# A change to a kernel

A Trainium2 kernel in Tile for eight cores. Each change is traced through the code before it is run; then its result is given, and at the end why.

## The inputs

From the reference program:

~~~python
D_MODEL = 1024
BATCH = 1
SEQ = 512
DEPTH = 2
D_MIX = D_MODEL
D_A = D_MIX // 2
N_HEADS_A = 8
HEAD_DIM_A = D_A // N_HEADS_A
CHUNK = 128
D_B = D_MIX - D_A
N_GROUPS_B = 8
HYENA_ORDER = 2
N_PROJ_B = HYENA_ORDER + 1
SHORT_K = 3
IN_COLS = 2 * D_A + N_PROJ_B * D_B
FILTER_EMB = 33
FILTER_BANDS = (FILTER_EMB - 1) // 2
FILTER_WIDTH = 64
FILTER_OUT_SCALE = 0.1
DECAY_TARGET = 1e-2
FAST_DECAY_PCT = 0.3
SLOW_DECAY_PCT = 1.5
MAX_DECAY = math.log(DECAY_TARGET) / FAST_DECAY_PCT
MIN_DECAY = math.log(DECAY_TARGET) / SLOW_DECAY_PCT
D_FF = 2816
HALF_STEP = 0.5
RMS_EPS = 1e-6
LN_EPS = 1e-5
kernel_name = 'hybrid_gmlp_hyena_macaron_encoder'
_drawn_inputs = setup_float32
def setup_float32(seed: int = 0) -> dict:
    key = jax.random.key(0)
    ks = iter(jax.random.split(key, 40))
    def nrm(shape, scale):
        return jax.random.normal(next(ks), shape, jnp.float32) * scale
    def gain(shape):
        return 1.0 + nrm(shape, 0.05)
    L = DEPTH
    return {
        'x': nrm((BATCH, SEQ, D_MODEL), 1.0),
        'ffn1_pre_g': gain((L, D_MODEL)),
        'ffn1_w_gate': nrm((L, D_MODEL, D_FF), D_MODEL ** -0.5),
        'ffn1_w_up': nrm((L, D_MODEL, D_FF), D_MODEL ** -0.5),
        'ffn1_w_down': nrm((L, D_FF, D_MODEL), D_FF ** -0.5),
        'ffn1_post_g': gain((L, D_MODEL)),
        'mix_pre_g': gain((L, D_MODEL)),
        'mix_w_in': nrm((L, D_MODEL, IN_COLS), D_MODEL ** -0.5),
        'gmlp_ln_g': gain((L, D_A)),
        'gmlp_ln_b': nrm((L, D_A), 0.02),
        'gmlp_w_s': nrm((L, N_HEADS_A, CHUNK, CHUNK), CHUNK ** -0.5),
        'gmlp_b_s': gain((L, N_HEADS_A, CHUNK)),
        'hy_conv_w': nrm((L, SHORT_K, N_PROJ_B * D_B), SHORT_K ** -0.5),
        'hy_conv_b': nrm((L, N_PROJ_B * D_B), 0.02),
        'hy_filt_w1': nrm((L, FILTER_EMB, FILTER_WIDTH), FILTER_EMB ** -0.5),
        'hy_filt_b1': nrm((L, FILTER_WIDTH), 0.1),
        'hy_filt_w2': nrm((L, FILTER_WIDTH, FILTER_WIDTH), FILTER_WIDTH ** -0.5),
        'hy_filt_b2': nrm((L, FILTER_WIDTH), 0.1),
        'hy_filt_w3': nrm((L, FILTER_WIDTH, FILTER_WIDTH), FILTER_WIDTH ** -0.5),
        'hy_filt_b3': nrm((L, FILTER_WIDTH), 0.1),
        'hy_filt_freq': gain((L, FILTER_WIDTH)),
        'hy_filt_w_out': nrm((L, FILTER_WIDTH, HYENA_ORDER * 2 * D_B), FILTER_OUT_SCALE * FILTER_WIDTH ** -0.5),
        'hy_skip': nrm((L, HYENA_ORDER, D_B), 0.5),
        'mix_w_out': nrm((L, D_MIX, D_MODEL), D_MIX ** -0.5),
        'mix_post_g': gain((L, D_MODEL)),
        'ffn2_pre_g': gain((L, D_MODEL)),
        'ffn2_w_gate': nrm((L, D_MODEL, D_FF), D_MODEL ** -0.5),
        'ffn2_w_up': nrm((L, D_MODEL, D_FF), D_MODEL ** -0.5),
        'ffn2_w_down': nrm((L, D_FF, D_MODEL), D_FF ** -0.5),
        'ffn2_post_g': gain((L, D_MODEL)),
    }
def setup_float32(seed=0):
    import zlib
    import numpy as np
    out = dict(_drawn_inputs(seed))
    spreads = {}
    factors = {'gmlp_ln_b': 4.33}
    for name, (base, spread) in spreads.items():
        noise = np.random.default_rng([zlib.crc32(name.encode()), seed]).standard_normal(out[name].shape)
        drawn = base * np.exp(spread * noise) if base else spread * noise
        out[name] = __import__('jax').numpy.asarray(drawn.astype(out[name].dtype))
    for name, factor in factors.items():
        out[name] = (out[name] * factor).astype(out[name].dtype)
    return out
def setup_inputs():
    return {k: jnp.asarray(v).astype(jnp.bfloat16) for k, v in setup_float32(0).items()}
~~~

## The kernel

This version passes the check below. Parts that the changes do not touch are left out, as marked.

~~~python
import math
import ml_dtypes
import numpy as np
import concourse.bass as bass
from concourse import mybir
BF = mybir.dt.bfloat16
F32 = mybir.dt.float32
ALU = mybir.AluOpType
ACTF = mybir.ActivationFunctionType
AX = mybir.AxisListType
GROUPS = [list(range(8))]
ALL8 = ("core_a", "core_b", "hbm")
L = 2
KM = [128, 128, 96]
TWO_PI = 2.0 * math.pi
MAGIC = 1.5 * 2.0**23
def input_shard_spec():
    col = (None, None, ALL8)
    return {
        "ffn1_w_gate": col, "ffn1_w_up": col, "ffn1_w_down": (None, ALL8, None),
        "ffn2_w_gate": col, "ffn2_w_up": col, "ffn2_w_down": (None, ALL8, None),
        "gmlp_ln_g": (None, ALL8), "gmlp_ln_b": (None, ALL8),
        "gmlp_w_s": (None, ALL8, None, None), "gmlp_b_s": (None, ALL8, None),
        "hy_skip": (None, None, ALL8),
    }
# ... lines 26 to 50 left out
def kq(j):
    return (j % 4) * 2 + j // 4
def weave(gen, points, hooks=None, finish=True):
    hooks = {} if hooks is None else hooks
    for i, p in enumerate(points):
        f = (lambda: next(gen, None)) if i + 1 < len(points) or not finish else (lambda: run(gen))
        hooks.setdefault(p, []).append(f)
    return hooks
def run(gen):
    for _ in gen:
        pass
class K:
    def __init__(self, tc, ins, outs):
        self.tc, self.nc, self.ins, self.out = tc, tc.nc, ins, outs[0]
        self.gates = {}
    def dep(self, later, earlier):
        self.tc.add_manual_dep(
            later.ins, earlier.ins.name,
            mybir.DependencyInfo(mybir.DependencyClass.Sync, mybir.DependencyReason.DATA),
            reason="pace",
        )
    def mm_tile(self, shape, dt=F32):
        return self.ps.tile(shape, dt, tag="mm", bufs=4, name="mmps")
    def warm(self, n, tag="wm"):
        ps = self.ps.tile([128, 512], F32, tag=tag, bufs=4 if tag == "mm" else 1, name="wm")
        for _ in range(n):
            self.nc.tensor.matmul(ps[:], lhsT=self.zeros[:, 0:128], rhs=self.zeros[:], start=True, stop=True)
    def load(self, dst, src, after=None):
        d = self.nc.sync.dma_start(out=dst, in_=src)
        if after is not None:
            self.dep(d, after)
        return d
    def table(self, func):
        t = self.sm.tile([128, 1], F32, tag="tab", bufs=1, name="tab")
        self.nc.scalar.activation(out=t[:], in_=self.mhalf, func=func, scale=-1.0)
    def ffn_weights(self, pre, l):
        p = self.wp
        wg = p.tile([128, 8, 352], BF, name=f"{pre}g{l}")
        wu = p.tile([128, 8, 352], BF, name=f"{pre}u{l}")
        wd = p.tile([128, 3, 1024], BF, name=f"{pre}d{l}")
        return wg, wu, wd
    def load_gu(self, pre, l, w, after=None, half=None, pieces=None):
        pieces = range(4) if half is None and pieces is None else pieces if half is None else (2 * half, 2 * half + 1)
        for i in pieces:
            k = i // 2 * 4
            dst, nm = ((w[0], "_w_gate"), (w[1], "_w_up"))[i % 2]
            src = self.ins[pre + nm][l].rearrange("(k p) n -> p k n", p=128)
            self.load(dst[:, k:k + 4, :], src[:, k:k + 4], after)
    def load_dn(self, pre, l, w, after=None):
        src = self.ins[pre + "_w_down"][l]
        self.load(w[2][:, 0:2, :], src[0:256, :].rearrange("(k p) n -> p k n", p=128), after)
        self.load(w[2][0:96, 2, :], src[256:352, :], after)
    def load_win(self, l, after=None):
        src = self.ins["mix_w_in"][l].rearrange("(k p) (b c) -> b p k c", p=128, c=512)
        for i, b in enumerate((2, 3, 0, 4, 1)):
            self.load(self.win[l][:, :, i], src[b][:, :, bass.ds(self.pid * 64, 64)], after)
    def load_wout(self, l, after=None):
        src = self.ins["mix_w_out"][l]
        self.load(self.wout[l][0:64, :], src[bass.ds(self.pid * 64, 64), :], after)
        self.load(self.wout[l][64:128, :], src[bass.ds(self.pid * 64 + 512, 64), :], after)
    def rsqrt(self, v, tag):
        r = self.sm.tile([128, 1], F32, tag=tag, bufs=2, name=tag)
        self.nc.gpsimd.tensor_tensor(out=r[:], in0=v, in1=self.mhalf, op=ALU.pow)
        return r
    def scaled(self, x, r2):
        h = self.sm.tile([128, 256], BF, tag="h", bufs=2, name="h")
        self.nc.vector.tensor_scalar(out=h[:], in0=x[:], scalar1=r2[:], scalar2=None, op0=ALU.mult)
        return h
    def send_h(self, half, h, pre_idx):
        nc, tc = self.nc, self.tc
        tp = [self.ps.tile([128, 128], BF, tag="bt", bufs=2, name="tp") for _ in range(2)]
        for u in range(2):
            nc.tensor.transpose(tp[u][:], h[:, u * 128:(u + 1) * 128], self.ident)
        hT = [self.sm.tile([128, 32, 4], BF, tag=f"hT{u}", bufs=2, name="hT") for u in range(2)]
        ev = self.ev[half]
        with tc.collective(replica_groups=GROUPS, shared_outs=[e[:] for e in ev], sems=2, stream=f"ag{half}") as cc:
            for u in range(2):
                g = self.cv[:, pre_idx * 8:(pre_idx + 1) * 8].rearrange("d (q u) -> d u q", u=2)[:, u, :]
                ev_done = nc.vector.tensor_tensor(
                    out=hT[u][:].rearrange("d x q -> d q x"), in0=tp[u][:].rearrange("d (q x) -> d q x", q=4),
                    in1=g.unsqueeze(2).broadcast_to([128, 4, 32]), op=ALU.mult,
                )
# ... lines 133 to 137 left out
    def norm_local(self, half):
        nc = self.nc
        xt, h0 = self.xt[half], self.h0[half]
        p = self.sm.tile([128, 2, 2], F32, tag="np", bufs=2, name="np")
        dg, tail = [], []
        def inv(t):
            v = self.sm.tile([128, 1], F32, tag=f"nv{t}", bufs=1, name="nv")
            nc.scalar.activation(out=v[:], in_=p[:, t, 0:1], func=ACTF.Sqrt, bias=p[:, t, 1:2])
            return v
        for t in range(2):
            for c in range(2):
                xs = xt[:, t, c * 512:(c + 1) * 512]
                acc = p[:, t, c:c + 1]
                if c == 1:
                    junk = self.sm.tile([128, 512], F32, tag="fa", bufs=1, name="fa")
                    nc.vector.scalar_tensor_tensor(out=junk[:], in0=xs, scalar=1.0 / 1024, in1=xs, op0=ALU.mult,
                                                   op1=ALU.mult, accum_out=acc)
                else:
                    junk = self.sm.tile([128, 512], BF, tag="junkN", bufs=2, name="junkN")
# ... lines 157 to 162 left out
        for t in range(2 * half):
            v = self.sm.tile([128, 1], F32, tag="nv", bufs=2, name="nv")
# ... lines 165 to 168 left out
        for t in range(2):
            d = self.sm.tile([128, 128], BF, tag="nd", bufs=2, name="nd")
# ... lines 171 to 198 left out
    def own_norm(self):
        nc = self.nc
        st = self.sm.tile([128, 2], F32, tag="st0", bufs=1, name="st0")
        for half in range(2):
            nc.vector.tensor_copy(self.x[half][:], self.xb[half][:])
        yield
        for half in range(2):
            junk = self.sm.tile([128, 256], BF, tag="junkA2", bufs=2, name="junkA2")
            nc.scalar.activation(out=junk[:], in_=self.xb[half][:], func=ACTF.Square, accum_out=st[:, half:half + 1])
        yield
        pm = self.ps.tile([128, 4], F32, tag="bt", bufs=2, name="pm")
        nc.tensor.matmul(pm[:, 0:2], lhsT=self.blk, rhs=st[:], start=True, stop=True)
        for half in range(2):
            nc.vector.tensor_scalar(out=self.msx[half][:], in0=pm[:, half:half + 1], scalar1=1e-6, scalar2=None, op0=ALU.add)
    def exchange(self, half, part):
        tc = self.tc
        rv = self.rv[half]
        with tc.collective(replica_groups=GROUPS, shared_outs=[r[:] for r in rv], sems=2, stream=f"rs{half}") as cc:
            for c in range(2):
                n = cc.remote_dma_broadcast_einops(
                    rv[c][:], part[c][:].rearrange("p q t n -> p (q t) n"), remote_sem=cc.sems[c],
                    rearrange="R (S p) f n -> S (f p) R n")
            for c in range(2):
                cc.wait_inc(cc.sems[c], n, acquire=[rv[c][:]])
    def sum_pe(self, rv, tag):
        s = self.mm_tile([128, 128]) if tag == "mm" else self.ps.tile([128, 128], F32, tag="bs", bufs=1, name="s")
        for r in range(8):
            self.summed = self.nc.tensor.matmul(s[:], lhsT=self.ident, rhs=rv[:, r, :], start=(r == 0), stop=(r == 7))
        return s
    def boundary(self, half, kind, l, pre_idx, fast=False, defer=False, late=True, root=False, table=None):
# ... lines 229 to 232 left out
        sx = self.sm.tile([128, 2, 2], F32, tag="sx", bufs=2, name="sx")
        sg = self.sm.tile([128, 256], F32, tag="sg", bufs=2, name="sg")
        junk = lambda t, dt: self.sm.tile([128, 128], dt, tag=t, bufs=2, name=t)
        cs = [slice(0, 128), slice(128, 256)]
        def square(c, s):
            nc.scalar.activation(out=junk("junkA", BF)[:], in_=s[:], func=ACTF.Square, accum_out=st[:, c:c + 1])
        def gained(c, s):
            nc.vector.scalar_tensor_tensor(out=sg[:, cs[c]], in0=s[:], scalar=scale, in1=self.post[kind][:, l, cs[c]],
                                           op0=ALU.mult, op1=ALU.mult)
        def cross(c):
            if pre_idx is not None:
                nc.scalar.activation(out=junk("junkA", BF)[:], in_=sg[:, cs[c]], func=ACTF.Square,
                                     accum_out=sx[:, 1, c:c + 1])
                nc.vector.scalar_tensor_tensor(out=junk("junkV", F32)[:], in0=sg[:, cs[c]], scalar=2.0, in1=x[:, cs[c]],
                                               op0=ALU.mult, op1=ALU.mult, accum_out=sx[:, 0, c:c + 1])
# ... lines 248 to 257 left out
        else:
            s0 = self.sm.tile([128, 128], F32, tag="trs", bufs=2, name="trs")
# ... lines 260 to 269 left out
        pm = self.ps.tile([128, 4], F32, tag="bt", bufs=2, name="pm")
        if root:
            for i, c in enumerate((2, 0, 1)):
                nc.tensor.matmul(pm[:, 0:1], lhsT=self.blk, rhs=st[:, c:c + 1], start=(i == 0), stop=(i == 2))
            r = self.sm.tile([128, 1], F32, tag="r1", bufs=2, name="r1")
# ... lines 275 to 278 left out
        else:
            nc.tensor.matmul(pm[:, 0:3], lhsT=self.blk, rhs=st[:], start=True, stop=True)
            v1 = self.sm.tile([128, 1], F32, tag="v1", bufs=2, name="v1")
            nc.vector.tensor_reduce(out=v1[:], in_=pm[:, 0:3], axis=AX.X, op=ALU.add)
            r = self.rsqrt(v1[:], "r1")
        if pre_idx is None:
            if not root:
                yield
            xo = self.sm.tile([128, 256], BF, tag="h", bufs=2, name="xo")
# ... lines 288 to 292 left out
        pm2 = self.ps.tile([128, 4], F32, tag="bt", bufs=2, name="pm2")
        nc.tensor.matmul(pm2[:], lhsT=self.blk, rhs=sx[:].rearrange("p k c -> p (k c)"), start=True, stop=True)
        cx = self.sm.tile([128, 2], F32, tag="cx", bufs=2, name="cx")
# ... lines 296 to 300 left out
        t1 = self.sm.tile([128, 1], F32, tag="t1", bufs=2, name="t1")
        nc.vector.tensor_scalar(out=t1[:], in0=cx[:, 1:2], scalar1=r[:], scalar2=cx[:, 0:1], op0=ALU.mult, op1=ALU.add)
        v2 = self.sm.tile([128, 1], F32, tag="v2", bufs=2, name="v2")
# ... lines 304 to 312 left out
    def send_unscaled(self, half, pre_idx, sg, r, cx):
        nc, tc = self.nc, self.tc
        x = self.x[half]
        h = self.sm.tile([128, 256], BF, tag="h", bufs=2, name="h")
# ... lines 317 to 321 left out
        t1 = self.sm.tile([128, 1], F32, tag="t1", bufs=2, name="t1")
        nc.vector.tensor_scalar(out=t1[:], in0=cx[:, 1:2], scalar1=r[:], scalar2=cx[:, 0:1], op0=ALU.mult, op1=ALU.add)
        v2 = self.sm.tile([128, 1], F32, tag="v2", bufs=2, name="v2")
# ... lines 325 to 327 left out
        d2 = self.sm.tile([32, 32], F32, tag="d2", bufs=2, name="d2")
# ... lines 329 to 333 left out
        mine = self.sm.tile([128, 32], F32, tag="rmine", bufs=2, name="rmine")
        nc.scalar.copy(out=mine[:], in_=pr[:])
        R = self.R
# ... lines 337 to 339 left out
    def send_out(self, half, xo):
        tc, nc = self.tc, self.nc
        ev = self.xt[half][:].rearrange("p t (r n) -> p (t r) n", r=4)
        pieces = [slice(i, i + 32) for i in range(0, 128, 32)]
        with tc.collective(replica_groups=GROUPS, shared_outs=[ev[c] for c in pieces], sems=4, stream=f"ag{half}") as cc:
            for i, c in enumerate(pieces):
                n = cc.remote_dma_broadcast_einops(ev[c], xo[c], remote_sem=cc.sems[i], repeat="R p f -> S p R f")
            for i, c in enumerate(pieces):
                cc.wait_inc(cc.sems[i], n, acquire=[ev[c]])
    def store_out(self, half, after=None):
        nc, ev = self.nc, self.xt[half][:].rearrange("p t (r n) -> p (t r) n", r=4)
        dst = self.out[0, half * 256:(half + 1) * 256, :].rearrange("(r s) (q n) -> q s r n", r=8, q=4)
        for q in range(4):
            eng = nc.sync if q % 2 == 0 or half == 0 else nc.scalar
            d = eng.dma_start(out=dst[q], in_=ev[q * 32:q * 32 + 32])
            if after is not None:
                self.dep(d, after)
    def tok(self, half, j):
        return self.ev[half][j // 4][:].rearrange("p r (x q) -> p (r x) q", q=4)[:, :, j % 4]
    def hview(self, half, j, first):
        src = self.h0[half][:, j, :] if first else self.tok(half, j)
        return src.rearrange("p (r t x) -> p t r x", r=8, t=2)
    def ffn_half(self, w, half, kind, l, hooks, R=None):
# ... lines 363 to 368 left out
        aT = self.sm.tile([128, 3, 256], BF, tag=f"aT{half}", bufs=1, name="aT")
        point = 0
        def at():
            nonlocal point
            self.last = mm
            for f in hooks.get(point, ()):
                f()
            point += 1
        for m in range(3):
            M = KM[m]
            for i, wt in enumerate((wg, wu)):
# ... lines 380 to 387 left out
                if i == 0:
                    sil = self.sm.tile([128, 256], BF, tag="sil", bufs=3, name="sil")
                    pre = ps
                    if R is not None:
                        pre = self.sm.tile([128, 256], F32, tag="gpre", bufs=2, name="gpre")
# ... lines 393 to 402 left out
        def down(ps, k, i, qs):
            K = KM[k]
            nc.tensor.matmul(ps, lhsT=aT[:K, k, (i % 2) * 128:(i % 2) * 128 + 128], rhs=self.cols(wd[:K, k, :], i // 2)[:, qs],
                             start=(k == 0), stop=(k == 2))
# ... lines 407 to 428 left out
    def part_tiles(self, half):
        return [self.sm.tile([128, 4, 2, 128], BF, tag=f"part{half}{c}", bufs=1, name="part") for c in range(2)]
    def cols(self, w, c):
        return w.rearrange("k (q c n) -> k c q n", q=4, c=2)[:, c]
    def put_part(self, part, ps, i, act=(0,)):
        o = part[i // 2][:, :, i % 2, :]
        src = ps[:].rearrange("p (a n) -> p a n", a=4)
        if i in act:
            self.nc.scalar.copy(out=o, in_=src)
        else:
            self.nc.vector.tensor_copy(o, src)
    def in_a(self, l, half):
        nc, w = self.nc, self.win[l]
        ps = self.mm_tile([128, 256])
        for j in range(8):
            nc.tensor.matmul(ps[:], lhsT=w[:, kq(j), 0:2, :],
                             rhs=self.tok(half, j), start=(j == 0), stop=(j == 7))
        nc.vector.tensor_copy(self.p01[:, 1 + half * 256:1 + (half + 1) * 256], ps[:])
    def in_v(self, l, half):
        nc, w = self.nc, self.win[l]
        ps = self.mm_tile([128, 2, 64])
        for t in range(2):
            for j in range(8):
                nc.tensor.matmul(ps[:, t, :], lhsT=self.tok(half, j)[:, t * 128:(t + 1) * 128],
                                 rhs=w[:, kq(j), 4, :], start=(j == 0), stop=(j == 7))
        return ps
    def gelu_v(self, half, ps):
        self.nc.scalar.activation(out=self.vg[half][:], in_=ps[:], func=ACTF.Gelu)
    def stats_v(self, half):
        nc, tc = self.nc, self.tc
        vg = self.vg[half]
        vst = self.sm.tile([128, 4], F32, tag=f"vst{half}", bufs=1, name="vst")
        nc.vector.tensor_reduce(out=vst[:, 0:2], in_=vg[:], axis=AX.X, op=ALU.add)
        sq = self.sm.tile([128, 2, 64], F32, tag="vsq", bufs=2, name="vsq")
        nc.vector.tensor_tensor(out=sq[:], in0=vg[:], in1=vg[:], op=ALU.mult)
        nc.vector.tensor_reduce(out=vst[:, 2:4], in_=sq[:], axis=AX.X, op=ALU.add)
        va = self.vall[half]
        with tc.collective(replica_groups=GROUPS, shared_outs=[va[:]], sems=1, stream=f"st{half}") as cc:
            n = cc.remote_dma_broadcast_einops(va[:], vst[:], remote_sem=cc.sems[0], repeat="R p f -> S p R f")
            cc.wait_inc(cc.sems[0], n, acquire=[va[:]])
    def in_b(self, l, half):
        nc, w = self.nc, self.win[l]
        ps = self.mm_tile([128, 256])
        for j in range(8):
            mm = nc.tensor.matmul(ps[:], lhsT=w[:, kq(j), 2:4, :],
                                  rhs=self.tok(half, j), start=(j == 0), stop=(j == 7))
        nc.scalar.copy(out=self.p2[64:128, 1 + half * 256:1 + (half + 1) * 256], in_=ps[64:128, :])
        nc.scalar.activation(out=self.ug[:, half * 256:(half + 1) * 256], in_=ps[0:64, :], func=ACTF.Gelu)
        self.gates[("in", l, half)] = mm
    def conv01(self, l, lo, hi):
        nc = self.nc
        ps = self.mm_tile([128, hi - lo, 128])
        for n in range(lo, hi):
            for k in range(3):
                nc.tensor.matmul(ps[:, n - lo, :], lhsT=self.p01[:, n * 128 + k:n * 128 + k + 128],
                                 rhs=self.dg[:, l * 3 + k, :], start=(k == 0), stop=(k == 2))
        for c in (slice(0, 64), slice(64, 128)):
            nc.vector.tensor_tensor(out=self.zc[:, lo:hi, c], in0=ps[:, :, c],
                                    in1=self.cb[:, l:l + 1, c].broadcast_to([128, hi - lo, 64]), op=ALU.add)
    def conv2(self, l, half):
        nc = self.nc
        hs = slice(64, 128)
        lo, hi = (0, 255) if half == 0 else (255, 512)
        ps = self.mm_tile([128, 512])
        for k in range(3):
            nc.tensor.matmul(ps[:, 0:hi - lo], lhsT=self.dg[hs, 6 + l * 3 + k, :], rhs=self.p2[hs, lo + k:hi + k],
                             start=(k == 0), stop=(k == 2))
        nc.scalar.activation(out=self.p2c[hs, lo:hi], in_=ps[hs, 0:hi - lo], func=ACTF.Identity,
                             bias=self.cv[hs, 60 + l:61 + l])
    def gmlp_norm(self, half):
        nc = self.nc
        tl = lambda n, w: self.sm.tile([128, w], F32, tag=n, bufs=2, name=n)
# ... lines 501 to 513 left out
        vn = self.sm.tile([128, 2, 64], BF, tag="vn", bufs=2, name="vn")
# ... lines 515 to 518 left out
    def gmlp_mix(self, l, half, vn):
        nc = self.nc
        ps = self.mm_tile([128, 2, 128])
        for t in range(2):
            nc.tensor.matmul(ps[0:64, t, :], lhsT=vn[:, t, :], rhs=self.wsT[:, l, :], start=True, stop=True)
        return ps
    def gmlp_gate(self, l, half, ps):
        nc = self.nc
        tg = self.sm.tile([64, 2, 128], F32, tag="tg", bufs=2, name="tg")
        nc.vector.scalar_tensor_tensor(
            out=tg[:], in0=ps[0:64], scalar=self.cv[0:64, 60 + l:61 + l],
            in1=self.E[:, l, :].unsqueeze(1).broadcast_to([64, 2, 128]), op0=ALU.mult, op1=ALU.add)
        nc.vector.tensor_tensor(out=self.ym_view(half, slice(0, 64)),
                                in0=tg[:].rearrange("p n (r t x) -> p (n r) t x", t=2, x=16),
                                in1=self.ug[:, half * 256:(half + 1) * 256].rearrange("p (r t x) -> p r t x", t=2, x=16),
                                op=ALU.mult)
    def ym_view(self, half, rows):
        return self.ym[rows, half].rearrange("c t (r x) -> c r t x", r=8)
    def spectrum_mul(self, l, o, z, fill=None):
        nc = self.nc
        Us = []
        for g in range(2):
            U = self.mm_tile([128, 2, 2, 64])
# ... lines 542 to 549 left out
        for g in range(2):
            Ub = self.sm.tile([128, 2, 2, 64], BF, tag="hU", bufs=2, name="hU")
# ... lines 552 to 556 left out
        for g in range(2):
            Ub = Ubs[g]
            A = self.sm.tile([128, 2, 2, 64], BF, tag="hA", bufs=2, name="hA")
            B = self.sm.tile([128, 2, 2, 64], BF, tag="hB", bufs=2, name="hB")
            Y = self.sm.tile([128, 2, 2, 64], BF, tag=f"hY{g}", bufs=2, name="hY")
# ... lines 562 to 568 left out
    def hyena1(self, l, fill, late):
# ... lines 570 to 576 left out
        z1 = self.sm.tile([128, 4, 64], BF, tag="z1", bufs=1, name="z1")
# ... lines 578 to 603 left out
    def gate2(self, half, y2):
        c = slice(half * 256, half * 256 + 256)
        self.nc.vector.tensor_tensor(out=self.ym_view(half, slice(64, 128)),
                                     in0=y2[half][64:128, :].rearrange("p (r t x) -> p r t x", t=2, x=16),
                                     in1=self.p2c[64:128, c].rearrange("p (r t x) -> p r t x", t=2, x=16), op=ALU.mult)
    def out_proj(self, l, half):
        nc = self.nc
        part = self.part_tiles(half)
        for i in range(4):
            ps = self.mm_tile([128, 512])
            nc.tensor.matmul(ps[:], lhsT=self.ym[:, half, i % 2, :], rhs=self.cols(self.wout[l][:], i // 2),
                             start=True, stop=True)
            self.put_part(part, ps, i, (0, 2))
        self.exchange(half, part)
    def filters(self):
# ... lines 619 to 621 left out
        for i in range(3):
            ps = self.ps.tile([128, 512], F32, tag="wm", bufs=1, name="fps")
            nc.tensor.matmul(ps[:], lhsT=lhs, rhs=h[:], start=True, stop=True)
            a = self.sm.tile([128, 512], F32, tag="fa", bufs=1, name="fa")
            nc.scalar.activation(out=a[:], in_=ps[:], func=ACTF.Identity, scale=self.fq[:], bias=self.fb[:, i:i + 1])
            yield
            k = self.sm.tile([128, 512], F32, tag="fk", bufs=1, name="fk")
# ... lines 629 to 631 left out
            h = self.sm.tile([128, 512], BF, tag="fh", bufs=2, name="fh")
# ... lines 633 to 637 left out
    def prep_taps(self):
        nc = self.nc
        self.fwp = self.cp.tile([128, 2, 2, 2, 64], BF, name="fwp")
        w = self.fwo[:].rearrange("r (o d) c -> r d o c", d=2)
        for k, j, sign in ((0, 0, 1.0), (0, 1, 1.0), (1, 0, 1.0), (1, 1, -1.0)):
            d = nc.gpsimd.tensor_scalar(out=self.fwp[:, k, j], in0=w[:, k], scalar1=sign, scalar2=None, op0=ALU.mult)
            self.dep(d, self.last)
    def taps(self, l, split=False):
# ... lines 646 to 648 left out
        sd = self.sm.tile([128, 4, 2, 2, 64], BF, tag="fs", bufs=2, name="fs")
        flat = lambda t: t.rearrange("r j o c -> r (j o c)")
        pss = []
        for n2 in range(2):
            ps = self.ps.tile([128, 2, 2, 2, 64], F32, tag="wm", bufs=1, name="tapps") if n2 == 0 or not split else \
# ... lines 654 to 670 left out
    def taps_out(self, l, sd, n2, ps):
# ... lines 672 to 679 left out
        if n2 == 0:
            lag0 = self.sm.tile([1, 2, 64], F32, tag="lag0", bufs=1, name="lag0")
# ... lines 682 to 700 left out
    def setup_first(self, C, w):
        nc, ins = self.nc, self.ins
        cp = self.cp
        self.xt = [cp.tile([128, 2, 1024], BF, name=f"xt{h}") for h in range(2)]
        self.h0 = [cp.tile([128, 8, 256], BF, name=f"h0{h}") for h in range(2)]
        def load_x(half, t):
            r = half * 256 + t * 128
            self.load(self.xt[half][:, t, :], ins["x"][0, r:r + 128, :])
        self.mhalf4 = cp.tile([128, 4], F32, name="mhalf4")
        nc.gpsimd.memset(self.mhalf4[:], -0.5)
        self.mhalf = self.mhalf4[:, 0:1]
        c1 = cp.tile([128, 384], BF, name="c1")
        V1 = cp.tile([16, 128], BF, name="V1")
        load_x(0, 0)
        nc.scalar.dma_start(out=self.xt[0][:, 1, :], in_=ins["x"][0, 128:256, :])
        self.load(c1[:], C["c1"][:, :])
        nc.scalar.dma_start(out=V1[:], in_=ins["ffn1_pre_g"].rearrange("l (k p) -> (l k) p", p=128))
        self.ident = c1[:, 0:128]
        self.blk = c1[:, 128:384].bitcast(F32)
        self.table(ACTF.Sqrt)
        self.load_gu("ffn1", 0, w, pieces=(0, 2))
        self.zeros = cp.tile([128, 512], BF, name="zeros")
        nc.gpsimd.memset(self.zeros[:], 0.0)
        self.zT = cp.tile([33, 512], BF, name="zT")
        nc.gpsimd.dma_start(out=self.zT[:], in_=C["zT"][:, :])
        fw1 = cp.tile([33, 2, 64], BF, name="fw1")
        nc.gpsimd.dma_start(out=fw1[:], in_=ins["hy_filt_w1"].rearrange("l e w -> e l w"))
        self.fw1 = fw1[:].rearrange("e l w -> e (l w)")
        self.zero = self.zeros[0:1, 0:256]
        self.pid = nc.sync.partition_id()
        self.xb = [cp.tile([128, 256], BF, name=f"xb{h}") for h in range(2)]
        self.x = [cp.tile([128, 256], F32, name=f"x{h}") for h in range(2)]
        self.msx = [cp.tile([128, 1], F32, name=f"msx{h}") for h in range(2)]
        self.VR = cp.tile([64, 128], BF, name="VR")
        nc.gpsimd.memset(self.VR[:], 0.0)
        for i, nm in enumerate(("hy_filt_b1", "hy_filt_b2", "hy_filt_b3", "hy_filt_freq")):
            nc.gpsimd.dma_start(out=self.VR[46 + i:47 + i, :], in_=ins[nm].rearrange("l w -> (l w)").unsqueeze(0))
        self.warm(5)
        first = self.norm_local(0)
        next(first)
        next(first)
        self.cv = cp.tile([128, 128], F32, name="cv")
        psv = self.ps.tile([128, 128], BF, tag="bt", bufs=2, name="psv")
        nc.tensor.transpose(psv[:, 0:16], V1[:], self.ident[0:16, 0:16])
        nc.vector.tensor_copy(self.cv[:, 0:16], psv[:, 0:16])
        self.warm(2)
        self.st = []
        for half in range(2):
            self.st.append(cp.tile([128, 3], F32, name=f"st{half}"))
            nc.gpsimd.memset(self.st[half][:, 2:3], 256e-6)
        run(first)
        self.table(ACTF.Silu)
        for t in range(2):
            d = nc.gpsimd.dma_start(out=self.xt[1][:, t, :], in_=ins["x"][0, 256 + t * 128:384 + t * 128, :])
            self.dep(d, self.normed)
    def load_own(self):
        for half in range(2):
            src = self.ins["x"][0, half * 256:(half + 1) * 256, :].rearrange("(r s) (q n) -> r q s n", r=8, q=4)
            self.load(self.xb[half][:], src[bass.ds(self.pid, 1)].rearrange("r q s n -> (r q) s n"))
    def loads_mid(self, C, after, dn):
        nc, ins = self.nc, self.ins
        cp = self.cp
        def ld(dst, src):
            self.load(dst, src, after)
        P64 = bass.ds(self.pid * 64, 64)
        cw = ins["hy_conv_w"].rearrange("l k (b c) -> (l k) b c", c=512)
        cbv = ins["hy_conv_b"].rearrange("l (b c) -> l b c", c=512)
        VR = self.VR
        self.post = {}
        def post(kind, nm):
            t = cp.tile([128, 2, 256], BF, name="post_" + nm)
            for l in range(2):
                ld(t[:, l, :], ins[nm][l].rearrange("(q n) -> q n", q=4).unsqueeze(1).broadcast_to([4, 32, 256]))
            self.post[kind] = t
        self.load_gu("ffn1", 0, self.w0, pieces=(1, 3))
        ld(VR[0:16, :], ins["mix_pre_g"].rearrange("l (k p) -> (l k) p", p=128))
        ld(VR[16:32, :], ins["ffn2_pre_g"].rearrange("l (k p) -> (l k) p", p=128))
        ld(VR[32:38, :].rearrange("r (b c) -> r b c", b=2), cw[:, 0:2, P64])
        ld(VR[38:44, 64:128], cw[:, 2, P64])
        ld(VR[44:46, 64:128], cbv[:, 2, P64])
        ld(VR[44:46, 0:64], ins["gmlp_ln_g"][:, :])
        self.fwr = cp.tile([128, 2, 64], BF, name="fwr")
        for i, nm in enumerate(("hy_filt_w2", "hy_filt_w3")):
            ld(self.fwr[:, i, :], ins[nm].rearrange("l w v -> (l w) v"))
        dn()
        self.load_own()
        post(0, "ffn1_post_g")
        self.fwo = cp.tile([128, 4, 64], BF, name="fwo")
        ld(self.fwo[:], ins["hy_filt_w_out"].rearrange("l w (a c) -> (l w) a c", c=512)[:, :, P64])
        self.dec = cp.tile([128, 4, 64], F32, name="dec")
        ld(self.dec[:], C["dec"][:, P64].rearrange("(n p) c -> p n c", p=128))
        self.skip = cp.tile([1, 2, 2, 64], BF, name="skip")
        ld(self.skip[:], ins["hy_skip"][:, :, :].unsqueeze(0))
        for kind, nm in ((1, "mix_post_g"), (2, "ffn2_post_g")):
            post(kind, nm)
        self.cb = cp.tile([128, 2, 128], BF, name="cb")
        for l in range(2):
            ld(self.cb[:, l, :].rearrange("p (b c) -> p b c", b=2), cbv[l, 0:2, P64].partition_broadcast(128))
        self.lnb = cp.tile([128, 2, 64], BF, name="lnb")
        ld(self.lnb[:], ins["gmlp_ln_b"][:, :].partition_broadcast(128))
        self.ws = cp.tile([128, 2, 128], BF, name="ws")
        ld(self.ws[:], ins["gmlp_w_s"][:, 0].rearrange("l m c -> m l c"))
        self.bs = cp.tile([1, 2, 128], BF, name="bs")
        ld(self.bs[:], ins["gmlp_b_s"].rearrange("l h m -> h l m"))
    def prep_cols(self):
        nc, cp = self.nc, self.cp
        psv = self.ps.tile([128, 128], BF, tag="bt", bufs=2, name="psv")
        nc.tensor.transpose(psv[:, 0:64], self.VR[:], self.ident[0:64, 0:64])
        nc.vector.tensor_copy(self.cv[:, 16:80], psv[:, 0:64])
        self.fq = cp.tile([128, 1], F32, name="fq")
        nc.vector.tensor_scalar(out=self.fq[:], in0=self.cv[:, 65:66], scalar1=1.0 / TWO_PI, scalar2=None, op0=ALU.mult)
        self.fb = cp.tile([128, 3], F32, name="fb")
        nc.vector.tensor_scalar(out=self.fb[:], in0=self.cv[:, 62:65], scalar1=self.fq[:], scalar2=None, op0=ALU.mult)
        self.fwb = cp.tile([128, 2, 128], BF, name="fwb")
        nc.gpsimd.memset(self.fwb[:], 0.0)
    def prep_fwb(self):
        nc = self.nc
        for l in range(2):
            c = slice(l * 64, l * 64 + 64)
            nc.vector.tensor_copy(self.fwb[c, :, c], self.fwr[c])
    def prep_diag(self, l, part):
        for k in range(3):
            i = part * 6 + l * 3 + k
            eng = self.nc.vector if l == 0 else self.nc.gpsimd
            d = eng.tensor_scalar(out=self.dg[:, i, :], in0=self.ident, scalar1=self.cv[:, 48 + i:49 + i],
                                  scalar2=None, op0=ALU.mult)
            if l:
                self.dep(d, self.last)
    def prep_mix(self):
        nc, cp = self.nc, self.cp
        self.wsT = cp.tile([128, 2, 128], BF, name="wsT")
        pst = self.ps.tile([128, 2, 128], BF, tag="wm", bufs=1, name="pst")
        for l in range(2):
            nc.tensor.transpose(pst[:, l, :], self.ws[:, l, :], self.ident)
        nc.vector.tensor_copy(self.wsT[:], pst[:])
        ones = cp.tile([1, 64], BF, name="ones")
        nc.gpsimd.memset(ones[:], 1.0)
        yield
        self.E = cp.tile([64, 2, 128], F32, name="E")
        pse = self.ps.tile([64, 2, 128], F32, tag="wm", bufs=1, name="pse")
        for l in range(2):
            nc.tensor.matmul(pse[:, l, :], lhsT=self.lnb[:, l, :], rhs=self.wsT[:, l, :], start=True, stop=False)
            nc.tensor.matmul(pse[:, l, :], lhsT=ones[:], rhs=self.bs[:, l, :], start=False, stop=True)
        nc.vector.tensor_copy(self.E[:], pse[:])
    def load_rows(self, dst, src, after, halves=(0, 1)):
        n = dst.shape[1]
        for k in (h * (n // 2) for h in halves):
            self.load(dst[:, k:k + n // 2], src[k * 128:(k + n // 2) * 128, :].rearrange("(k p) f -> p k f", p=128), after)
    def build(self):
        nc, tc, ins = self.nc, self.tc, self.ins
        C = _constants(nc)
        E = mybir.EngineType
        with tc.sbuf_pool(name="wp", bufs=1) as self.wp, tc.sbuf_pool(name="cp", bufs=1) as self.cp, \
                tc.sbuf_pool(name="sm", bufs=1) as self.sm, tc.psum_pool(name="ps", bufs=1) as self.ps, \
                tc.manual_schedule(engines={E.PE, E.Activation, E.DVE}):
            cp = self.cp
            W = {}
            for l in range(2):
                for pre in ("ffn1", "ffn2"):
                    W[pre, l] = W[pre, 0] if pre == "ffn1" and l else self.ffn_weights(pre, l)
            self.win = [self.wp.tile([128, 8, 5, 64], BF, name=f"win{l}") for l in range(2)]
            self.wout = [self.wp.tile([128, 1024], BF, name=f"wout{l}") for l in range(2)]
            self.F = self.wp.tile([128, 4, 1024], BF, name="F")
            self.FT = self.wp.tile([128, 8, 512], BF, name="FT")
            self.Kr = [self.wp.tile([128, 2, 4, 64], BF, name=f"Kr{l}") for l in range(2)]
            self.Ki = [self.wp.tile([128, 2, 4, 64], BF, name=f"Ki{l}") for l in range(2)]
            self.ev = [[cp.tile([128, 8, 128], BF, name=f"ev{h}{u}") for u in range(2)] for h in range(2)]
            self.rv = [[cp.tile([128, 8, 128], BF, name=f"rv{h}{c}") for c in range(2)] for h in range(2)]
            self.p01 = cp.tile([128, 514], BF, name="p01")
            self.p2 = cp.tile([128, 514], BF, name="p2")
            self.p2c = cp.tile([128, 512], BF, name="p2c")
            self.ug = cp.tile([64, 512], BF, name="ug")
            self.vg = [cp.tile([128, 2, 64], F32, name=f"vg{h}") for h in range(2)]
            self.R = cp.tile([128, 8, 32], F32, name="R")
            self.ones32 = cp.tile([32, 128], F32, name="ones32")
            nc.gpsimd.memset(self.ones32[:], 1.0)
            self.vall = [cp.tile([128, 8, 4], F32, name=f"vall{h}") for h in range(2)]
            self.zc = cp.tile([128, 4, 128], BF, name="zc")
            self.ym = cp.tile([128, 2, 2, 128], BF, name="ym")
            self.dg = cp.tile([128, 12, 128], BF, name="dg")
            self.w0 = W["ffn1", 0]
            self.setup_first(C, W["ffn1", 0])
            self.loads_mid(C, None, lambda: self.load_dn("ffn1", 0, W["ffn1", 0]))
            for t in (self.p01, self.p2):
                nc.gpsimd.memset(t[:, 0:1], 0.0)
                nc.gpsimd.memset(t[:, 513:514], 0.0)
            BP = (2, 4, 7, 8, 12, 13)
            for l in range(2):
                w = W["ffn1", l]
                mid = (lambda: self.load_win(l, self.last), lambda: self.load_wout(l, self.last))
                add = lambda hooks, p, *f: hooks.setdefault(p, []).extend(f)
                diag = [lambda q=q, l=l: self.prep_diag(l, q) for q in range(2)]
                if l == 0:
                    tp = self.taps(l)
                if l == 0:
                    hooks = {7: [self.prep_cols], 9: [self.prep_fwb]}
                    flt = self.filters()
                    weave(self.norm_local(1), (5, 7, 10, 11, 13), hooks)
                    step = lambda: next(flt, None)
                    for p in (8, 9, 12, 13, 14, 16):
                        add(hooks, p, step)
                else:
                    hooks = weave(self.boundary(1, 2, 0, 1), BP, {2: [mid[0]], 9: [mid[1]]})
                    add(hooks, 3, lambda: self.prep_diag(1, 1))
                part = self.ffn_half(w, 0, 0, l, hooks)
                self.exchange(0, part)
                hooks = weave(self.boundary(0, 0, l, 2 + l), BP)
                if l == 0:
                    add(hooks, 3, mid[0])
                    add(hooks, 6, lambda: self.load_rows(self.F, C["F"], self.last))
                    add(hooks, 0, self.prep_taps)
                    hooks[2].insert(0, step)
                    for p in (3, 5):
                        add(hooks, p, step)
                    weave(self.own_norm(), (0, 1, 3), hooks)
                    weave(self.prep_mix(), (5, 13), hooks)
                    weave(tp, (8, 9, 10, 11, 12), hooks)
                else:
                    pass
                add(hooks, 9, lambda: self.table(ACTF.Sqrt))
                part = self.ffn_half(w, 1, 0, l, hooks)
                self.exchange(1, part)
                if l == 0:
                    for q in range(2):
                        diag[q]()
                bn = self.boundary(1, 0, l, 2 + l, fast=True, late=False, root=True, table=ACTF.Gelu)
                sp = self.spectrum(l)
                self.in_a(l, 0)
                next(bn)
                next(sp)
                next(bn)
                if l == 0:
                    self.load_rows(self.FT, C["FT"], self.summed, (0,))
                next(bn)
                ps = self.in_v(l, 0)
                next(bn)
                self.gelu_v(0, ps)
                self.in_b(l, 0)
                run(bn)
                self.stats_v(0)
                w = W["ffn2", l]
                if l == 0:
                    self.load_rows(self.FT, C["FT"], self.hT_done, (1,))
                else:
                    self.load_gu("ffn2", l, w, after=self.hT_done, pieces=(0,))
                self.conv01(l, 0, 1)
                run(sp)
                self.in_a(l, 1)
                ps = self.in_v(l, 1)
                self.gelu_v(1, ps)
                vn = [self.gmlp_norm(0)]
                self.conv01(l, 1, 4)
                self.stats_v(1)
                def fill1():
                    self.in_b(l, 1)
                    self.conv2(l, 0)
                    g = self.gates["in", l, 1]
                    if l == 0:
                        self.load_wout(l, g)
                    self.load_gu("ffn2", l, w, after=g, pieces=(1, 2, 3) if l else None)
                    self.load_dn("ffn2", l, w, after=g)
                self.hyena1(l, fill1, (lambda: vn.append(self.gmlp_norm(1)),
                                       lambda: self.gmlp_gate(l, 0, self.gmlp_mix(l, 0, vn[0]))))
                mx = []
                def fill2():
                    self.conv2(l, 1)
                    mx.append(self.gmlp_mix(l, 1, vn[1]))
                    self.warm(4)
                self.hyena2(l, fill2, lambda: self.gmlp_gate(l, 1, mx[0]))
                self.table(ACTF.Sqrt)
                self.out_proj(l, 0)
                self.out_proj(l, 1)
                bn = self.boundary(0, 1, l, 4 + l, fast=True, defer=True, root=True, table=ACTF.Silu)
                bb = self.boundary(1, 1, l, 4 + l, fast=True)
                fill = (lambda n: next(tp)) if l == 0 else self.warm
                if l == 0:
                    tp = self.taps(1, split=True)
                self.warm(1)
                next(bn)
                next(bn)
                fill(2)
                next(bn)
                fill(2)
                if l:
                    self.warm(2, "mm")
                next(bn)
                next(bn)
                next(bb)
                next(bb)
                self.warm(3, "wm" if l else "mm")
                hooks = {0: [lambda: next(bb), lambda: run(bn)]}
                if l == 0:
                    add(hooks, 0, lambda: next(tp))
                weave(bb, (0, 5, 10), hooks)
                if l == 0:
                    add(hooks, 1, lambda: self.load_gu("ffn1", 1, W["ffn1", 1], self.last, half=0))
                    add(hooks, 2, lambda: run(tp))
                part = self.ffn_half(w, 0, 2, l, hooks, self.R)
                self.exchange(0, part)
                hooks = weave(self.boundary(0, 2, l, 1 if l == 0 else None), BP if l == 0 else (3, 5, 7, 8))
                if l == 0:
                    add(hooks, 2, lambda: self.load_gu("ffn1", 1, W["ffn1", 1], self.last, half=1))
                    add(hooks, 3, lambda: self.prep_diag(1, 0))
                    add(hooks, 4, lambda: self.load_dn("ffn1", 1, W["ffn1", 1], self.last))
                part = self.ffn_half(w, 1, 2, l, hooks)
                self.exchange(1, part)
            bn = self.boundary(1, 2, 1, None, fast=True, root=True)
            self.table(ACTF.Sqrt)
            next(bn)
            self.store_out(0, self.summed)
            next(bn)
            run(bn)
            self.store_out(1)
def kernel(tc, ins, outs):
    K(tc, ins, outs).build()
~~~

## The check

Each version is built for the chip and then run in the instruction-level simulator with its race detector on. The run must end, and the outputs must be finite and agree with the reference within bounds. A version can fail by a data race, a semaphore race, a deadlock, NaN or inf, wrong values, a read of memory that it has not written, or a refusal by the build. The simulator fills memory that was never written with NaN and refuses most reads of bytes that still belong to an earlier tile. Tile gives a tile its slot at its first write; tiles of one tag take their slots in the order in which the code first writes them, while other ready work may be reordered; a deadlock over slots is found when the kernel is built.

## Change 1, to the kernel above

~~~diff
--- before.py
+++ after.py
@@ -913,8 +913,8 @@
                     for p in (3, 5):
                         add(hooks, p, step)
                     weave(self.own_norm(), (0, 1, 3), hooks)
-                    weave(self.prep_mix(), (5, 13), hooks)
-                    weave(tp, (8, 9, 10, 11, 12), hooks)
+                    weave(self.prep_mix(), (5, 7), hooks)
+                    weave(tp, (8, 9, 10, 12, 13), hooks)
                 else:
                     pass
                 add(hooks, 9, lambda: self.table(ACTF.Sqrt))
~~~

### Trace

1. The diff has one hunk with two lines, both in the `l == 0` branch that builds the hooks for `ffn_half(w, 1, 0, 0, hooks)`. The second stage of `prep_mix` moves from point 13 to point 7; it touches `E`, `ones`, `bs`, `lnb`, `wsT` and a `wm` PSUM tile (bufs=1). The five stages of `taps(0)` move from points 8,9,10,11,12 to 8,9,10,12,13; they touch `wm`, `fs` and the taps' outputs. No shape, semaphore or tile size changes.

2. Hook order by hand. `weave` appends, and `boundary` is woven first with `BP = (2, 4, 7, 8, 12, 13)`. After the change point 5 holds a filter step, then `prep_mix` stage 1. Point 7 holds the boundary's third stage, then `prep_mix` through `run(gen)`. Point 8 holds boundary, then taps 1. Point 9 holds taps 2, then the `Sqrt` table. Point 10 holds taps 3. Point 12 holds boundary, then taps 4. Point 13 holds the boundary's end, then `run(tp)`.

3. Does point 13 exist? The old code already placed the boundary's last stage and the last stage of `prep_mix` at 13, and the first `ffn_half` call has a filter step at 16. The same function counts points with `point += 1` for both halves. Both generators are finished by `run`, since `finish=True`.

4. Are the operands of the moved stage written by point 7? `wsT` is written by `nc.vector.tensor_copy(self.wsT[:], pst[:])` in stage 1 at point 5. `ones` is memset before the `yield`. `lnb` and `bs` are loaded in `loads_mid`, called before the loop with `after=None`. The matmuls therefore have tracked producers and Tile adds the waits. Starting earlier can only make PE wait longer.

5. Can that longer wait close a cycle through the sync queue? The loads of `lnb`, `ws` and `bs` are emitted before `mid[0]`, whose loads wait on `self.last` at point 3, and before the `F` rows, gated at point 6. Even those gates are matmuls emitted ahead of the `pse` matmuls at point 7. No load needed at point 7 waits for a later PE instruction. Closed.

6. `wm` slot, one buffer. The first trip is stage 1: `pst` is written by two transposes and read by the `wsT` copy within the same stage, so it is releasable before point 7. The middle trip is `pse` at point 7: four matmuls, then `nc.vector.tensor_copy(self.E[:], pse[:])`, all in one `run`. The last trip is the taps' tiles from point 8. Formerly the order was pst, taps, pse; now it is pst, pse, taps. `pse` is no longer live across any yield, so a taps tile never waits on a reader emitted later.

7. Could a filter `fps` tile still hold `wm` when `pse` comes? Filter steps in this half lie at 2, 3 and 5; the 5 step precedes stage 1. The printed activation `a` reads `ps` before the `yield`, so no `fps` remains unread by that line.

8. PSUM contents of `pse`: [64,2,128] F32 is 1 KiB in one bank. For `l=0`, `start=True` then `start=False` completes its sum before the `start=True` of `l=1` clears the bank's bits. The Trainium skill's PSUM page says that clear affects bits and not data, so the finished columns survive. The order inside is unchanged.

9. Taps across a wider span: point 11 is now empty, and the boundary's stages at 12 and 13 fall before taps 4 and 5. Could taps hold a tile whose tag the boundary also rotates? The printed taps tiles for `split=False` are `fs`, `wm` and `lag0`; the boundary's printed tags are `sx`, `sg`, `trs`, `bt`, `h` and scalars, with `bs` or `mm` for the sum. No shared tag shows. The rest of `taps`, `taps_out` and `boundary` is left out and stays undecided. The boundary also ran between taps 4 and 5 at point 12 before.

10. Do consumers still follow? The spectrum is created after `ffn_half` and `exchange(1, part)`, hence after point 13. `E` is read in `gmlp_gate` and `wsT` in `gmlp_mix`, both later still. `prep_taps` at point 0 and the last filter step at 5 still precede taps 1 at 8.

11. No fault follows from the printed lines. The riskiest access is the `pse` write at point 7 into the single `wm` slot; it is closed by the `wsT` copy that releases `pst` and by the `E` copy that releases `pse` before point 8. The remaining doubt lies in the unseen tags of `taps_out`. The forecast is that the version passes.

Verdict before the run: it passes the check (chance of passing: 91 in 100).

### Result

The version passed the check.

## Why change 1 passed

A near version deadlocked:

~~~text
concourse.bass_interp.DeadlockException: Deadlock detected!
Tile pse_666 (needed by I-667, InstMatmult from kernel.py::842) is waiting for a slot of tag 'wm' of pool 'ps' (bufs=1); all of that tag's slots are held by tapps_641.
If the tiles on a line above must be live at the same time, raise bufs= for their tag or give some of them another tag.
Core 0, ins I-668, InstMatmult from kernel.py::843 deadlocked waiting for instruction I-667, InstMatmult from kernel.py::842 to start in instruction I-668
Core 0, ins I-669, InstMatmult from kernel.py::842 deadlocked waiting for instruction I-668, InstMatmult from kernel.py::843 to start in instruction I-669
[cut]
~~~

From that version to this one:

~~~diff
--- before.py
+++ after.py
@@ -914,5 +914,5 @@
                         add(hooks, p, step)
                     weave(self.own_norm(), (0, 1, 3), hooks)
-                    weave(self.prep_mix(), (5, 13), hooks)
+                    weave(self.prep_mix(), (5, 7), hooks)
                     weave(tp, (8, 9, 10, 12, 13), hooks)
                 else:
~~~

The weak place is the single `wm` slot (`tag="wm", bufs=1`), shared by `pst`, `pse` and the taps' tile `tapps`. `weave(self.prep_mix(), (5, 7), hooks)` keeps it right: `pse` is written and copied out by `nc.vector.tensor_copy(self.E[:], pse[:])` at point 7, before the taps begin at point 8.

The near version has the same taps points, (8, 9, 10, 12, 13), but `prep_mix` at (5, 13). At point 13 its second stage stands before the taps' final `run`, because `prep_mix` is woven first. The message says `pse_666` waits for a `wm` slot and that `tapps_641` holds it. The matmul of `pse` is thus ahead of the work, emitted in the taps' last stage, that would release `tapps_641`. PE, Activation and DVE are all in `manual_schedule`, and the message shows I-668, the next matmul, waiting for I-667 to start, so PE stands at `pse`. Of the taps, only the last stage is emitted after `pse`, so the work that releases `tapps_641` must lie there; its lines, and the engine that reads the tile, are left out.

The earlier passing kernel also had `prep_mix` at (5, 13), but its taps ended at 12, before `pse`. The rule, from code and message: with one slot and the engines' order fixed by `manual_schedule`, a tile's last reader must not be emitted behind work on its engine that waits for the next tile's first write.

On a chip. No chip run of this version is shown, and a pass in the simulator leaves that open.

The trace in hindsight. The forecast was right. Step 6 decided it, with the order pst, pse, taps in the one-buffer `wm` tag.

Step 6 is false in one phrase: "`pse` is no longer live across any yield". It never was: `pse` is allocated, written and copied after the only `yield`, in the old version too. The tile that can outlive a stage is, by the near version's message, `tapps`. The trace did not say that moving the taps' end to 13 alone would have put `pse` ahead of it.

Step 9's list of the boundary's printed tags leaves out `junkA` and `junkV`; no printed taps tile uses either, so its conclusion stands.

Steps 7 and 9 rested partly on left-out lines of `filters`, `taps`, `taps_out` and `boundary`. The pass settles those slot doubts.

To carry over. When stages of generators that share a one-buffer PSUM tag are moved between hook points, list per point the order in which the hooks were added, and check that each tile's last reader is emitted before the next tile's first write.
